# A change to a kernel

A Trainium2 kernel in raw Bass. Each change is traced through the code before it is run; then its result is given, and at the end why.

## The inputs

From the reference program:

~~~python
D_MODEL = 1024
BATCH = 1
SEQ = 1024
DEPTH = 2
DEC_BATCH = 8
DEC_SEQ = 16
PAST_LEN = 512
CHUNK = 64
QBLOCK = 128
EPS = 1e-6
NEG = -1e30
CONV_W = 256
CONV_K = 3
MLA_HEADS = 4
Q_LORA = 256
KV_LORA = 128
QK_NOPE = 128
QK_ROPE = 64
V_HEAD = 128
MLA_W = MLA_HEADS * V_HEAD
MLA_THETA = 10000.0
MLA_SCALE = (QK_NOPE + QK_ROPE) ** -0.5
SWA_HEADS = 4
SWA_KV_HEADS = 2
SWA_G = SWA_HEADS // SWA_KV_HEADS
SWA_HD = 64
SWA_W = SWA_HEADS * SWA_HD
WINDOW = 128
SWA_CACHE = WINDOW - CHUNK
SWA_THETA = 150000.0
D_MIX = CONV_W + MLA_W + SWA_W
IN_SIZES = (CONV_W, CONV_W, CONV_W, CONV_W,
            Q_LORA, KV_LORA, QK_ROPE, MLA_W,
            SWA_HEADS * SWA_HD, SWA_KV_HEADS * SWA_HD, SWA_KV_HEADS * SWA_HD, SWA_W)
D_IN = sum(IN_SIZES)
kernel_name = "hybrid_stream_conv_mla_swasink_step"
_drawn_inputs = setup_inputs
def setup_inputs(seed: int = 0) -> dict:
    key = jax.random.key(seed)
    ks = jax.random.split(key, 21)
    def nrm(k, shape, scale):
        return jax.random.normal(k, shape, jnp.float32) * scale
    return {
        "x_prompt": nrm(ks[0], (BATCH, SEQ, D_MODEL), 1.0),
        "x_sample": nrm(ks[1], (DEC_BATCH, DEC_SEQ, D_MODEL), 1.0),
        "c_prompt": nrm(ks[2], (BATCH, D_MODEL), 1.0),
        "c_sample": nrm(ks[3], (DEC_BATCH, D_MODEL), 1.0),
        "cache_conv": nrm(ks[4], (DEPTH, DEC_BATCH, CONV_K - 1, CONV_W), 1.0),
        "cache_mla_ckv": nrm(ks[5], (DEPTH, DEC_BATCH, PAST_LEN, KV_LORA), 1.0),
        "cache_mla_krope": nrm(ks[6], (DEPTH, DEC_BATCH, PAST_LEN, QK_ROPE), 1.0),
        "cache_swa_k": nrm(ks[7], (DEPTH, DEC_BATCH, SWA_CACHE, SWA_KV_HEADS, SWA_HD), 1.0),
        "cache_swa_v": nrm(ks[8], (DEPTH, DEC_BATCH, SWA_CACHE, SWA_KV_HEADS, SWA_HD), 1.0),
        "norm_g": 1.0 + nrm(ks[9], (DEPTH, D_MODEL), 0.05),
        "w_mod": nrm(ks[10], (DEPTH, D_MODEL, 3 * D_MODEL), D_MODEL ** -0.5),
        "b_mod": nrm(ks[11], (DEPTH, 3 * D_MODEL), 0.01),
        "w_in": nrm(ks[12], (DEPTH, D_MODEL, D_IN), D_MODEL ** -0.5),
        "conv_w": nrm(ks[13], (DEPTH, CONV_K, CONV_W), CONV_K ** -0.5),
        "q_norm_g": 1.0 + nrm(ks[14], (DEPTH, Q_LORA), 0.05),
        "kv_norm_g": 1.0 + nrm(ks[15], (DEPTH, KV_LORA), 0.05),
        "w_uq": nrm(ks[16], (DEPTH, Q_LORA, MLA_HEADS * (QK_NOPE + QK_ROPE)), Q_LORA ** -0.5),
        "w_ukv": nrm(ks[17], (DEPTH, KV_LORA, MLA_HEADS * (QK_NOPE + V_HEAD)), KV_LORA ** -0.5),
        "swa_sink": nrm(ks[18], (DEPTH, SWA_HEADS), 1.0),
        "w_out": nrm(ks[19], (DEPTH, D_MIX, D_MODEL), D_MIX ** -0.5),
        "final_norm_g": 1.0 + nrm(ks[20], (D_MODEL,), 0.05),
    }
def setup_inputs(seed=0):
    import zlib
    import numpy as np
    out = dict(_drawn_inputs(seed))
    spreads = {}
    factors = {'cache_mla_krope': 3.418, 'q_norm_g': 8.0, 'swa_sink': 8.0}
    for name, (base, spread) in spreads.items():
        noise = np.random.default_rng([zlib.crc32(name.encode()), seed]).standard_normal(out[name].shape)
        drawn = base * np.exp(spread * noise) if base else spread * noise
        out[name] = __import__('jax').numpy.asarray(drawn.astype(out[name].dtype))
    for name, factor in factors.items():
        out[name] = (out[name] * factor).astype(out[name].dtype)
    return out
~~~

## The kernel

This version passes the check below. Parts that the changes do not touch are left out, as marked.

~~~python
import numpy as np
import concourse.bass as bass
from concourse import mybir
F32 = mybir.dt.float32
F32R = mybir.dt.float32r
BF16 = mybir.dt.bfloat16
ACT = mybir.ActivationFunctionType
ALU = mybir.AluOpType
AX = mybir.AxisListType
P = 128
D = 1024
KD = D // P
DEPTH = 2
SEQ, NB, TS = 1024, 8, 16
NTOK = SEQ + NB * TS
# ... lines 16 to 35 left out
N_SHIFT_SCALE, N_GATE = 8, 4
# ... lines 37 to 57 left out
def plan_attention():
    groups, job, unit = [], 0, 0
    def add(kind, idx, jobs, keys):
# ... lines 61 to 66 left out
    for t in range(ST):
        add("swa_p", t, 1, [t - 1, t] if t else [t])
    add("swa_s", ST, HEADS, list(range(5)))
    for t in range(ST):
        add("mla_p", t, HEADS, list(range(t + 1)))
    for b in range(NB):
        add("mla_s", b, 1, list(range(5)))
# ... lines 74 to 99 left out
def plan_steps():
# ... lines 101 to 124 left out
    for gi, g in enumerate(GROUPS):
# ... lines 126 to 128 left out
        at = [len(units) * i // len(js) for i in range(len(js))]
# ... lines 130 to 136 left out
        for q, n in enumerate(units):
            if q == 0:
# ... lines 139 to 147 left out
                if gi in GATE_AT or gi in NEXT_AT:
                    put("mod", gi)
# ... lines 150 to 181 left out
    def __init__(self, nc, name, per, first=0):
        self.sem, self.per, self.name, self.first = nc.alloc_semaphore(name), per, name, first
    def at(self, layer, k):
        return layer * self.per + k + self.first
# ... lines 186 to 188 left out
    def link(self, ins, sig=None):
        sig = sig or self.own
# ... lines 191 to 193 left out
def build(nc, io):
    H_AT, X_AT, G_AT, RAW_AT, SPL_AT, TAB_AT, ZT_AT, SM_AT = (
        0, 73728, 115200, 152064, 168448, 184832, 194048, 203424)
    base = -(-nc.sbuf_base // 32) * 32
    def at(name, off, shape, dt=F32):
        return nc.alloc_sbuf_tensor_at(name, shape, dt, offset=base + off)
    h_hi = at("h_hi", H_AT, [P, KD, NTOK], F32R)
    h_lo = at("h_lo", H_AT + 36864, [P, KD, NTOK], F32R)
    x = at("x", X_AT, [P, KD, NTOK])
    vrows = at("vrows", X_AT + 36864, [V_ROWS, P])
    ccrow = at("ccrow", X_AT + 37376, [2 * NB, CONVW])
    cq = at("cq", X_AT, [P, 2, NTOK])
    ckvT = at("ckvT", X_AT + 9216, [P, NTOK])
    ckv = at("ckv", X_AT + 13824, [P, TILES, P])
    krT = at("krT", X_AT + 18432, [P, NTOK])
    sqT = at("sqT", X_AT + 23040, [P, 2, NTOK])
    skT = at("skT", X_AT + 32256, [P, NTOK])
    sv = at("sv", X_AT + 36864, [P, TILES, P])
    cache_at = [X_AT, X_AT + 4096, X_AT + 32256, X_AT + 23040, X_AT + 27136]
    raw_ckv = [at(f"raw_ckv{i}", a, [P, 4, P]) for i, a in enumerate(cache_at)]
    raw_kr = [at(f"raw_kr{i}", a + 2048, [P, 4, P]) for i, a in enumerate(cache_at)]
    mix = at("mix", G_AT, [P, KD, NTOK])
    tok = at("tok", G_AT, [P, TILES, D])
    raw = at("raw", RAW_AT, [P, 2, KD, 256])
# ... lines 218 to 225 stand in the diff
    kr_tok = at("kr_tok", SPL_AT + 12288, [P, TILES, 64])
    sk_tok = at("sk_tok", SPL_AT + 14592, [P, 2, P])
    crow = at("crow", SPL_AT, [1 + NB, D])
    frow = at("frow", SPL_AT + 8192, [KD, P])
    csil = at("csil", SPL_AT + 4096, [1 + NB, D])
    tab = at("tab", TAB_AT, [P, 2, NTOK])
    qas = at("qas", ZT_AT + 2048, [P, NB, 64])
    rot = at("rot", ZT_AT, [P, NTOK])
    svT = at("svT", ZT_AT + 4608, [P, NTOK])
    UW = 2 + SEQ + NB * (TS + 2)
    u = at("u", ZT_AT, [P, 2, UW])
    w_uqT = at("w_uqT", SPL_AT + 2048, [P, HEADS, 2 * P])
    mq = at("mq", SPL_AT + 8192, [P, 2, HEADS, P])
    probs_lo = at("probs_lo", H_AT, [P, 6, 1024])
    probs_hi = at("probs_hi", X_AT + 23040, [P, 2, 1024])
    qa = at("qa", H_AT + 24576, [P, HEADS, NTOK])
    qr = at("qr", H_AT + 43008, [P, 2, NTOK])
    pT = at("pT", H_AT + 52224, [P, 3, 512])
    oL = at("oL", H_AT + 58368, [P, 2, HEADS, P])
    ckvT_c = [at("ckvT_c0", H_AT + 62464, [P, 512]), at("ckvT_c1", H_AT + 66560, [P, 512])]
    krT_c = [at("krT_c0", H_AT + 64512, [P, 512]), at("krT_c1", H_AT + 68608, [P, 512])]
    sk_c = at("sk_c", H_AT + 66560, [P, 4, P])
    sv_c = at("sv_c", H_AT + 68608, [P, 4, P])
    skT_c = at("skT_c", H_AT + 70656, [P, 512])
    small = [SM_AT]
    def sm(name, shape, dt=F32):
        size = int(np.prod(shape[1:])) * (2 if dt == BF16 else 4)
        t = at(name, small[0], shape, dt)
        small[0] += -(-size // 32) * 32
        return t
    ident = sm("ident", [P, P])
    ones = sm("ones", [P, 1])
    mhalf = sm("mhalf", [P, TILES])
    vec = sm("vec", [P, V_ROWS])
# ... lines 260 to 271 stand in the diff
    rstdl = sm("rstdl", [P, 2, TILES])
    qrs = sm("qrs", [P, NB, 64])
    state_tok = at("state_tok", H_AT + 72704, [2 + 2 * NB, CONVW])
    smax = sm("smax", [P, SLOTS, HEADS])
    nmax = sm("nmax", [P, SLOTS, HEADS])
# ... lines 277 to 283 stand in the diff
    kr_lo = at("kr_lo", SPL_AT + 4608, [P, NTOK], F32R)
    qa_hi = [at(f"qa_hi{i}", a, [P, HEADS, P], F32R) for i, a in enumerate((ZT_AT, X_AT + 36864))]
    qa_lo = [at(f"qa_lo{i}", a, [P, HEADS, P], F32R) for i, a in enumerate((ZT_AT + 6656, X_AT + 38912))]
# ... lines 287 to 293 stand in the diff
    modw = at("modw", H_AT, [P, KD, 2 * D])
    xT = nc.dram_tensor("xT_scratch", (P, KD, NTOK), F32).ap()
    def sg(name, per=0, first=0):
        return Signal(nc, name, per, first)
    plans = {last: plan_loads(last) for last in (False, True)}
    w_in = [sg(f"weights_landed{s}", plans[False][2][s], 16) for s in range(2)]
    vec_in = sg("vectors_landed", 16 * 7, 16 * 7)
    tab_in = sg("rope_table_landed", 16 * 3, 16)
    swc_in = sg("swa_cache_landed", 32)
    mlc_in = [sg(f"mla_cache_landed{s}", 48 * len(range(s, NB, CACHE_SLOTS))) for s in range(CACHE_SLOTS)]
    x_in = [sg(f"residual_landed{s}", 16) for s in range(2)]
# ... lines 305 to 317 left out
    row_c = sg("modulation_row_copied", N_GATE + N_SHIFT_SCALE)
# ... lines 319 to 367 left out
    ct_T = sg("caches_turned", 1 + 2 * NB)
    ct_c = sg("caches_copied", 1 + 2 * NB)
# ... lines 370 to 373 left out
    s_const = sg("constants_landed")
    s_tok = [sg(f"tokens_landed{i}") for i in range(3)]
    s_modw = [sg(f"first_modulation_landed{i}") for i in range(4)]
    s_row = sg("first_modulation_rows_summed")
    s_rowc = sg("first_modulation_rows_copied")
    s_mod = sg("first_modulation_summed")
    s_modc = sg("first_modulation_copied")
    s_c = sg("c_landed")
    s_cs = sg("c_silu")
    s_cT = sg("c_turned")
    s_xT = sg("tokens_turned")
# ... lines 385 to 390 stand in the diff
    s_out = sg("y_stored")
    def zset(c):
        return psum[:, 3 * (c % 2):3 * (c % 2) + 3, 0:BLK]
    def b3(t):
        return t.rearrange("p (n t) -> p n t", t=BLK)
    def blk(n):
        return slice(n * BLK, (n + 1) * BLK)
    def spread(ap, n):
        return ap.unsqueeze(2).broadcast_to([ap.shape[0], ap.shape[1], n])
    def tile(t):
        return slice(t * P, (t + 1) * P)
    HALVES = (slice(0, 64), slice(64, 128))
    QUADS = [(0, 32), (32, 0), (64, 96), (96, 64)]
    def w_views(c, last):
        if c >= NIN:
            s = plans[last][1][("out", (c - NIN) // 2)]
            src = raw[:, s[0], :, (c % 2) * P:(c % 2 + 1) * P]
# ... lines 408 to 410 left out
        r = raw[:, s[0], :, :]
        if pair == KV_KR and c % 2 == 1:
            src = r[:, :, 128:192].unsqueeze(2).broadcast_to([P, KD, 2, 64])
# ... lines 414 to 419 left out
    def job_shape(j):
# ... lines 421 to 427 left out
        return HEADS * TS, 1, 640, False
    def s_view(j):
        rows, nh, w, _ = job_shape(j)
        s = psum[0:rows, 2 * (j % 2):2 * (j % 2) + 2, :].rearrange("p a b -> p (a b)")
# ... lines 432 to 437 left out
    def p_view(j):
        rows, nh, w, _ = job_shape(j)
        s = probs(j)[0:rows, :]
# ... lines 441 to 443 left out
    with nc.Block() as block:
        @block.sync
        def _(sp):
            sp.dma_start(ident[:], io["c_ident"]).then_inc(s_const.sem, 16)
            sp.dma_start(masks_f[:], io["c_masks"]).then_inc(s_const.sem, 16)
            sp.dma_start(crow[0:1, :], io["c_prompt"]).then_inc(s_c.sem, 16)
            sp.dma_start(crow[1:1 + NB, :], io["c_sample"]).then_inc(s_c.sem, 16)
# ... lines 451 to 455 left out
            def load_pair(layer, i, slot):
                c0, w = PAIRS[i]
                src = io["w_in"][layer].rearrange("(k p) n -> p k n", p=P)[:, :, c0:c0 + w]
                for ks in ((slice(4, 8), slice(0, 4)) if i == CV_H else (slice(0, KD),)):
                    sp.dma_start(raw[:, slot, ks, 0:w], src[:, ks]).then_inc(w_in[slot].sem, 16)
            def load_vectors(layer):
# ... lines 462 to 468 left out
                sp.dma_start(sink[:], io["swa_sink"][layer].unsqueeze(0).broadcast_to([P, HEADS]))\
                    .then_inc(vec_in.sem, 16)
            load_vectors(0)
            for k in range(KD):
                sp.dma_start(modw[:, k, :], io["w_mod"][0, tile(k), 0:2 * D]).then_inc(s_modw[k // 2].sem, 16)
# ... lines 474 to 479 left out
            def layer(L, last):
# ... lines 481 to 494 left out
                def load(x):
# ... lines 496 to 500 left out
                    if kind in ("gate", "next"):
                        lm, col = (L, 2 * D + 256 * i) if kind == "gate" else (L + 1, 256 * i)
                        src = io["w_mod"][lm].rearrange("(k p) n -> p k n", p=P)[:, :, col:col + 256]
                        for ks in ((slice(4, 8), slice(0, 4)) if col == 0 else (slice(0, KD),)):
                            sp.dma_start(raw[:, slot, ks], src[:, ks]).then_inc(sem, 16)
# ... lines 506 to 517 left out
                    else:
                        cols = slice(256 * i, 256 * i + 256)
                        src = io["w_out"][L, 0:768].rearrange("(k p) n -> p k n", p=P)[:, :, cols]
                        for kv in range(2):
                            src2 = io["w_out"][L, 768 + 128 * kv:896 + 128 * kv].rearrange(
                                "(g p) n -> p g n", g=2)[:, :, cols]
                            sp.dma_start(raw[HALVES[kv], slot, 6:8, :], src2).then_inc(sem, 16)
                        sp.dma_start(raw[:, slot, 0:6, :], src).then_inc(sem, 16)
# ... lines 526 to 559 left out
                todo = [(-1 if b < 2 else ST + 0.5 if b == 2 else FIRST_S - 1.5 if b < CACHE_SLOTS
                         else FIRST_S + b - CACHE_SLOTS + 0.5, cache, b) for b in range(NB)]
# ... lines 562 to 585 left out
            for t in range(TILES):
                sp.wait_ge(s_ya.sem, t + 1)
                sp.wait_ge(s_yv.sem, t + 1)
                dst = (io["y_sample"].rearrange("b t d -> (b t) d") if t == ST
                       else io["y_prompt"][0, tile(t), :])
                sp.dma_start(dst, tok[:, t, :]).then_inc(s_out.sem, 16)
            sp.wait_ge(s_out.sem, 16 * TILES)
            sp.wait_ge(outs.sem, outs.at(DEPTH, 0))
            sp.wait_ge(x_out.sem, x_out.at(DEPTH - 1, 0))
        @block.gpsimd
        def _(pool):
# ... lines 597 to 603 stand in the diff
                    lane.link(pool.tensor_tensor(mix[:, 0, :], mix[:, 0, :], mix[:, k, :], ALU.add), acc_x)
                pool.wait_ge(mean_x.sem, mean_x.at(lane.layer, 1))
                if before:
                    pool.wait_ge(bc_x.sem, bc_x.at(lane.layer, NBLK))
                pool.tensor_tensor(rstd[:], mean[:], mhalf[:], ALU.pow).then_inc(rstd_x.sem, 1)
            def layer(L, last):
                lane = Lane(pool, L)
                pool.wait_ge(z_act.sem, z_act.at(lane.layer, 2 * Q_LAT + 2))
                pool.tensor_tensor(mix[:, 1, :], mix[:, 1, :], mix[:, 5, :], ALU.add).then_inc(lat_acc.sem, 1)
                for i in range(2):
                    pool.wait_ge(lat_mean.sem, lat_mean.at(lane.layer, i + 1))
# ... lines 615 to 621 left out
        def _(pe):
# ... lines 623 to 632 left out
            def turn_vectors(lane):
                pe.wait_ge(vec_in.sem, vec_in.at(lane.layer, 16 * 7))
                pe.matmul(psum[:, 7, 0:V_ROWS], vrows[:], ident[0:V_ROWS, 0:V_ROWS], start=True, stop=True)
                for j in range(2):
                    mm = pe.transpose(psum[:, 7, 64 + 16 * j:80 + 16 * j], ccrow[:, tile(j)], ident[0:16, 0:16])
                mm.then_inc(small_T.sem, 1)
            def x_spread(lane, final=False):
                for n in range(NBLK):
                    if n == 0:
                        pe.wait_ge(rstd_x.sem, rstd_x.at(lane.layer, 0))
                    elif n == 1 and not final:
                        pe.wait_ge(small_v.sem, small_v.at(lane.layer, 0))
                    elif n == 2:
                        pe.wait_ge(scaled_x.sem, scaled_x.at(lane.layer, 2))
                    for i in range(3):
                        mm = pe.matmul(psum[:, 6 + n % 2, tile(i)],
                                       rstd[:, 3 * n + i:3 * n + i + 1].broadcast_to([P, P]),
# ... lines 650 to 656 stand in the diff
                for half in range(2):
                    n = 2 * t + half
                    if t >= 2:
                        pe.wait_ge((s_xa, s_xv)[half].sem, t - 1)
                    for k in range(4):
# ... lines 662 to 667 stand in the diff
            mm.then_inc(s_cT.sem, 1)
            pe.wait_ge(s_cT.sem, 3)
            before = Lane(pe, -1)
            turn_vectors(before)
            for k in range(KD):
                if k % 2 == 0:
                    pe.wait_ge(s_modw[k // 2].sem, 32)
                if k == 0:
# ... lines 676 to 682 stand in the diff
                if k == 5:
                    x_sums(before, 0)
                    x_sums(before, KD - 1)
# ... lines 686 to 693 stand in the diff
                lane = Lane(pe, L)
                plan = plans[last][1]
                def modulation(kind, i, sig):
# ... lines 697 to 704 stand in the diff
                    pe.wait_ge(z_dve.sem, z_dve.at(lane.layer, c - 1))
                    for n in range(NBLK):
                        for k in range(KD):
                            for i, (w, h) in enumerate(((w_hi, h_hi), (w_lo, h_hi), (w_hi, h_lo))):
                                mm = pe.matmul(psum[:, 3 * s + n, 0:BLK], w[s][:, k, :], h[:, k, blk(n)],
                                               start=(k == 0 and i == 0), stop=(k == KD - 1 and i == 2))
                    mm.then_inc(z_done.sem, 1)
                def first_chunks(c, base):
                    pe.wait_ge(lo_w.sem, lo_w.at(lane.layer, c + 2))
                    pe.wait_ge(z_dve.sem, z_dve.at(lane.layer, c))
                    def part(s, n, half):
# ... lines 716 to 720 left out
                    for n in range(NBLK - 1):
                        for half in range(2):
                            pe.wait_ge(lo_h.sem, lo_h.at(lane.layer, base + 2 * n + half + 1))
                            part(0, n, half)
                            part(1, n, half)
                    for half in range(2):
                        pe.wait_ge(lo_h.sem, lo_h.at(lane.layer, base + 2 * (NBLK - 1) + half + 1))
# ... lines 728 to 747 left out
                for n in range(3):
                    if n:
                        pe.wait_ge(svt_c.sem, svt_c.at(lane.layer, n))
                    for i in range(4 if n < 2 else 1):
                        mm = pe.transpose(psum[:, 7, tile(i)], svT[:, tile(4 * n + i)], ident[:])
# ... lines 753 to 756 left out
                for m in range(2 * NBLK):
# ... lines 758 to 761 left out
                    for t in range(3):
                        mm = pe.matmul(psum[:, 6 + m % 2, tile(t)],
                                       rstdl[:, i, 3 * n + t:3 * n + t + 1].broadcast_to([P, P]), ident[:],
# ... lines 765 to 767 left out
                def turned(n, parts):
# ... lines 769 to 772 left out
                    for out, in_, k in parts:
                        mm = pe.transpose(psum[0:out[0], 4 + n % 2, out[1]:out[1] + k], in_, ident[0:k, 0:k])
# ... lines 775 to 782 left out
                turned(5, [((2 + 2 * NB, P * j), state[:, j, :], P) for j in range(2)])
# ... lines 784 to 825 left out
                def cache(gi, part):
# ... lines 827 to 835 left out
                    for i in range(4):
                        mm = pe.transpose(psum[:, 7, tile(i)], src[:, i, :], ident[:])
# ... lines 838 to 841 left out
                def scores(j):
# ... lines 843 to 857 left out
                    elif g["kind"] == "swa_s":
# ... lines 859 to 861 left out
                        for a, b, keys in ((0, 512, skT_c[half, :]), (512, 640, skT[half, SEQ:NTOK])):
                            pe.matmul(out[:, a:b], sqT[half, i % 2, tile(ST)], keys, start=True, stop=False)
                            mm = pe.matmul(out[:, a:b], own8, block_mask[:, a:b], start=False, stop=True)
# ... lines 865 to 876 left out
                            for n, (q, k) in enumerate(((qa_hi[t % 2][:, i, :], ckv_hi), (qa_hi[t % 2][:, i, :], ckv_lo),
                                                        (qa_lo[t % 2][:, i, :], ckv_hi),
                                                        (qst[t % 2][:, i % 2, i // 2, :], kr_hi),
                                                        (qst[t % 2][:, i % 2, i // 2, :], kr_lo))):
                                pe.matmul(out[:, a:b], q, k[:, a:b], start=(n == 0), stop=(n == 4 and b < w))
                        mm = pe.matmul(out[:, w - CH:w], half_rows[0:1, :], band_mask[0:1, 256 - CH:256],
                                       start=False, stop=True)
                    else:
                        pe.wait_ge(ct_c.sem, ct_c.at(lane.layer, turned_for[gi]))
                        pe.wait_ge(qas_ok.sem, qas_ok.at(lane.layer, 2))
                        for a, e, kc, kr_ in ((0, 512, ckvT_c[t % 2][:], krT_c[t % 2][:]),
# ... lines 888 to 894 stand in the diff
                    g = UNIT_OF[n]
                    i = g["units"].index(n)
                    if n >= 2:
                        pe.wait_ge(pt_c[COPIER[n - 2]].sem, pt_c[COPIER[n - 2]].at(lane.layer, COPIES[n - 2]))
                    else:
                        pe.wait_ge(qa_c.sem, qa_c.at(lane.layer, HEADS * NBLK))
                    if i == 0:
                        pe.wait_ge(p_ok.sem, p_ok.at(lane.layer, g["jobs"][-1] + 1))
                    out = psum[:, 4 + n % 2, :]
                    if g["kind"] == "mla_s":
                        for k in range(5):
                            mm = pe.matmul(out[:, 64 * k:64 * k + 64], probs(g["jobs"][0])[0:64, tile(k)], ident[0:64, 0:64],
                                           start=True, stop=True)
                    else:
                        for h in range(HEADS):
# ... lines 910 to 913 left out
                            mm = pe.transpose(out[:, tile(h)], pr, ident[:])
# ... lines 915 to 954 left out
                rows = 0
                for what, i in STEPS:
# ... lines 957 to 965 left out
                        up_values(i)
                    elif what == "mod" and (i in GATE_AT or not last):
                        free_bank7()
                        if i in GATE_AT:
                            modulation("gate", GATE_AT[i], gate_mm)
                        else:
                            modulation("next", NEXT_AT[i], next_mm)
                        rows += 1
                        bank7[:] = [row_c, rows]
                    elif what == "modT" and (i in GATE_AT or not last):
                        pe.wait_ge(row_c.sem, row_c.at(lane.layer, rows))
# ... lines 977 to 983 stand in the diff
                chunks(NIN + 2, NCHUNK - 2)
                chunk(NCHUNK - 2, 0)
                pe.wait_ge(uv_ok.sem, uv_ok.at(lane.layer, TILES))
                if not last:
                    turn_vectors(lane)
                chunk(NCHUNK - 1, 1)
                x_sums(lane, 0)
                x_sums(lane, KD - 1)
            with pe.Fori(0, DEPTH - 1) as L:
                layer(L, False)
            layer(DEPTH - 1, True)
            x_spread(Lane(pe, DEPTH), final=True)
            for t in range(TILES):
                if t % 3 == 0:
                    pe.wait_ge(scaled_x.sem, scaled_x.at(DEPTH, 2 * (t // 3) + 2))
                for half in range(2):
                    if t >= 1:
                        pe.wait_ge((s_ya, s_yv)[half].sem, t)
                    for k in range(4):
                        mm = pe.transpose(psum[:, 2 * half, tile(k)], x[:, 4 * half + k, tile(t)], ident[:])
                    mm.then_inc(s_yT.sem, 1)
        @block.scalar
        def _(act):
# ... lines 1007 to 1020 left out
            def layer(L, last):
# ... lines 1022 to 1026 left out
                def rotate(src, pick, sig):
                    for i, (a, b) in enumerate(QUADS):
                        ins = act.activation(pick(rot[a:a + 32, :]), src[b:b + 32], ACT.Copy)
# ... lines 1030 to 1055 left out
                for n in range(NBLK):
                    width = BLK if n < NBLK - 1 else SEQ - (NBLK - 1) * BLK
                    cols = slice(n * BLK, n * BLK + width)
                    for half in range(2):
                        ks = slice(4 * half, 4 * half + 4)
                        act.wait_ge(scaled_x.sem, scaled_x.at(lane.layer, 2 * n + half + 1))
                        for k in range(4 * half, 4 * half + 4):
                            lane.link(act.activation(x[:, k, cols], x[:, k, cols], ACT.Identity,
                                                     bias=mod[:, 0, k, 0:1], scale=amul[:, k, 0:1]))
# ... lines 1065 to 1084 left out
                for n in range(9):
# ... lines 1086 to 1095 left out
                    elif n == 5:
                        out, in_ = state_tok[:], src[0:2 + 2 * NB, 0:CONVW]
# ... lines 1098 to 1141 left out
                def exps(j):
                    rows, nh, w, has_sink = job_shape(j)
# ... lines 1144 to 1148 left out
                    for h in range(nh):
                        ins = act.activation(p_view(j)[:, h, :], s_view(j)[:, h, :], ACT.Exp, bias=nmax[0:rows, s, h:h + 1],
                                             scale=scale, accum_out=psum_p[0:rows, s, h:h + 1])
# ... lines 1152 to 1154 left out
                def out(g):
# ... lines 1156 to 1161 left out
                    else:
# ... lines 1163 to 1165 left out
                        lane.link(act.activation(
                            oL[:, 0].rearrange("p (j a) t -> p a j t", a=2)[:, :, :, TS * b:TS * b + TS],
# ... lines 1168 to 1215 left out
                for n in range(NBLK):
                    for half in range(2):
                        ks = slice(4 * half, 4 * half + 4)
# ... lines 1219 to 1227 left out
                        act.wait_ge(z_dve.sem, z_dve.at(lane.layer, NIN + k + 1))
                        x_square(lane, k)
                assert last or lane.count[act_step.name] == ACT_STEPS
            with act.Fori(0, DEPTH - 1) as L:
                layer(L, False)
            layer(DEPTH - 1, True)
            act.wait_ge(sum_x.sem, sum_x.at(DEPTH, 0))
            for t in range(TILES):
                act.wait_ge(s_yT.sem, 2 * t + 1)
                act.activation(tok[:, t, 0:512], psum[:, 0, :], ACT.Copy).then_inc(s_ya.sem, 1)
        @block.vector
# ... lines 1239 to 1245 stand in the diff
            dve.tensor_scalar(csil[:], csil[:], 0.5, None, ALU.mult).then_inc(s_cs.sem, 1)
            for t in range(TILES):
                dve.wait_ge(s_xT.sem, 2 * t + 2)
# ... lines 1249 to 1255 stand in the diff
            def x_mean(lane):
                dve.wait_ge(sum_x.sem, sum_x.at(lane.layer, 1))
                lane.link(dve.tensor_scalar(mean[:], psum[:, 6, 0:TILES], 1.0 / D, EPS, ALU.mult, ALU.add), mean_x)
            def next_vectors(lane):
                dve.wait_ge(small_T.sem, small_T.at(lane.layer, 1))
                lane.link(dve.tensor_copy(vec[:], psum[:, 7, 0:V_ROWS]), small_v)
                lane.link(dve.tensor_copy(convc[:], psum[:, 7, 64:96].rearrange("p (j c) -> p j c", j=2)), small_v)
                dve.wait_ge(vec_in.sem, vec_in.at(lane.layer, 16 * 7))
                lane.link(dve.tensor_scalar(nsink[:], sink[:], -1.0, None, ALU.mult))
            def next_modulation(lane):
                both = mod[:, 0:2].rearrange("p a k c -> p (a k) c")
                lane.link(dve.tensor_tensor(both, both, spread(vec[:, V_BMOD:V_BMOD + 16], 1 + NB), ALU.add))
                lane.link(dve.scalar_tensor_tensor(amul[:], mod[:, 1], 1.0, spread(vec[:, V_G:V_G + KD], 1 + NB),
                                                   ALU.add, ALU.mult), mod_v)
            def x_scale(lane, n, half):
                dve.wait_ge(bc_x.sem, bc_x.at(lane.layer, n + 1))
                xb = x[:, 4 * half:4 * half + 4, blk(n)]
                lane.link(dve.tensor_tensor(xb, xb, psum[:, 6 + n % 2, 0:BLK].unsqueeze(1).broadcast_to([P, 4, BLK]),
                                            ALU.mult), scaled_x)
            before = Lane(dve, -1, dve_before)
            next_vectors(before)
# ... lines 1277 to 1283 stand in the diff
            dve.wait_ge(s_modc.sem, 1)
            next_modulation(before)
            dve.sem_inc(z_dve.sem, 1)
            def layer(L, last):
                lane = Lane(dve, L, dve_step)
                tt = lambda *a, sig=None: lane.link(dve.tensor_tensor(*a), sig)
                stt = lambda *a, sig=None: lane.link(dve.scalar_tensor_tensor(*a), sig)
                ts = lambda *a, sig=None: lane.link(dve.tensor_scalar(*a), sig)
                cp = lambda *a, sig=None: lane.link(dve.tensor_copy(*a), sig)
                def split_w(c):
                    _, src, view = w_views(c, last)
                    dve.wait_ge(hi_w.sem, hi_w.at(lane.layer, c + 1))
                    if c >= 2:
                        dve.wait_ge(z_done.sem, z_done.at(lane.layer, c - 1))
                    tt(view(w_lo[c % 2]), src, view(w_hi[c % 2]).bitcast(F32), ALU.subtract, sig=lo_w)
                def rope(out, z, c_, s_, r, sig):
                    tt(out, z, c_, ALU.mult)
                    tt(r, r, s_, ALU.mult)
                    tt(out, out, r, ALU.add, sig=sig)
                def per_sample(ap):
                    return ap[:, SEQ:NTOK].rearrange("p (b t) -> p b t", t=TS)
# ... lines 1305 to 1307 left out
                xs = x[:, :, SEQ:NTOK].rearrange("p k (b t) -> p k b t", t=TS)
                def each(ap):
                    return ap.unsqueeze(3).broadcast_to([P, KD, NB, TS])
                def lo(n, half, src, base=0):
                    ks = slice(4 * half, 4 * half + 4)
                    dve.wait_ge(hi_h.sem, hi_h.at(lane.layer, base + 2 * n + half + 1))
# ... lines 1314 to 1320 left out
                tt(xs, xs, each(mod[:, 0, :, 1:]), ALU.add, sig=h_smp)
                for half in range(2):
                    lo(NBLK - 1, half, x)
                for c in range(NIN):
# ... lines 1325 to 1335 left out
                    elif pair == SK_SV and j == 1:
                        cp(b3(svT[:]), z, sig=z_dve)
                    elif pair in (KV_KR, SK_SV, S_Q):
# ... lines 1339 to 1342 left out
                        tt(out, out, rot[:], ALU.add, sig=roped)
                    elif pair in (S_G, M_G0, M_G1):
                        k = {S_G: 6, M_G0: 2, M_G1: 4}[pair] + j
                        stt(b3(mix[:, k, :]), b3(mix[:, k, :]), 1.0, z, ALU.add, ALU.mult, sig=z_dve)
                    elif pair == CV_H:
                        dve.wait_ge(lat_sum.sem, lat_sum.at(lane.layer, 1))
                        cp(b3(mix[:, j, :]), z, sig=z_dve)
                    elif pair == CV_C:
                        up, us = u[:, j, 0:2 + SEQ], u[:, j, 2 + SEQ:].rearrange("p (b t) -> p b t", t=TS + 2)
# ... lines 1352 to 1355 left out
                        cp(us[:, :, 0:2], convc[:, j, :].rearrange("p (b t) -> p b t", t=2))
# ... lines 1357 to 1359 left out
                        tt(us[:, :, 2:], z[:, 2, SEQ - 2 * BLK:].rearrange("p (b t) -> p b t", t=TS), per_sample(y),
                           ALU.mult, sig=z_dve)
                        for i in range(3):
                            w = vec[:, V_CONV + 2 * i + j:V_CONV + 2 * i + j + 1]
                            for out, in_ in ((y[:, 0:SEQ], up[:, i:i + SEQ]), (per_sample(y), us[:, :, i:i + TS])):
                                if i == 0:
                                    ts(out, in_, w, None, ALU.mult)
                                else:
                                    stt(out, in_, w, out, ALU.mult, ALU.add)
                        cp(state[:, j, 0:2], up[:, SEQ:SEQ + 2])
                        cp(state[:, j, 2:].rearrange("p (b t) -> p b t", t=2), us[:, :, TS:TS + 2])
                    elif pair == CV_B:
                        tt(b3(mix[:, j, :]), z, b3(mix[:, j, :]), ALU.mult, sig=z_dve)
                    else:
                        r = (rot, svT)[j]
                        stt(b3(r[:]), b3(r[:]), 1.0, z, ALU.add, ALU.mult, sig=z_dve)
                        stt(mix[:, j, :], r[:], 0.5, mix[:, j, :], ALU.mult, ALU.mult, sig=conv_ok if j else None)
                    if c == 2 * SPLIT_AFTER - 1:
                        dve.wait_ge(lat_sum.sem, lat_sum.at(lane.layer, 1))
                        for i, width in enumerate((128, 256)):
                            ts(meanl[:, i, :], psum[:, 6, 16 * i:16 * i + TILES], 1.0 / width, EPS, ALU.mult, ALU.add,
                               sig=lat_mean)
                    if c == 2 * SPLIT_AFTER + 1:
                        for i in range(2):
                            for n in range(NBLK):
# ... lines 1385 to 1389 left out
                                else:
                                    tt(cq[:, :, blk(n)], cq[:, :, blk(n)], r.unsqueeze(1).broadcast_to([P, 2, BLK]),
# ... lines 1392 to 1394 left out
                for k in range(2):
                    dve.wait_ge(mq_mm.sem, mq_mm.at(lane.layer, k + 1))
                    cp(mq[:, k], psum[:, 6 + k, :].rearrange("p (h c) -> p h c", h=HEADS), sig=mq_c)
# ... lines 1398 to 1402 left out
                for a, half in enumerate(HALVES):
                    ins = dve.tensor_copy(
                        qrs[half, :, 32 * a:32 * a + 32].rearrange("p b (j t) -> p b j t", j=2),
                        qr[half, :, SEQ:NTOK].rearrange("p j (b t) -> p b j t", t=TS))
                    lane.link(ins, qrs_ok if a else None)
                dve.wait_ge(qa_c.sem, qa_c.at(lane.layer, HEADS * NBLK))
                for a in range(2):
                    cp(qas[:, :, 32 * a:32 * a + 32].rearrange("p b (j t) -> p b j t", j=2),
                       qa[:].rearrange("p (j a) t -> p a j t", a=2)[:, a, :, SEQ:NTOK]
                       .rearrange("p j (b t) -> p b j t", t=TS), sig=qas_ok)
                def maxima(j):
                    rows, nh, w, has_sink = job_shape(j)
                    s = slot_of(j)
                    dve.wait_ge(score.sem, score.at(lane.layer, j + 1))
                    lane.link(dve.tensor_reduce(smax[0:rows, s, 0:nh], s_view(j), AX.X, ALU.max))
                    if not has_sink:
                        ts(nmax[0:rows, s, 0:nh], smax[0:rows, s, 0:nh], -MLA_SCALE, None, ALU.mult, sig=negmax)
# ... lines 1420 to 1422 left out
                    tt(esink[:, s, 0:nh], nmax[:, s, 0:nh], sink[:, h0:h0 + nh], ALU.add, sig=negmax)
                def normalise(j):
                    rows, nh, w, has_sink = job_shape(j)
                    s = slot_of(j)
                    dve.wait_ge(expd.sem, expd.at(lane.layer, j + 1))
                    total = psum_p[0:rows, s, 0:nh]
                    if has_sink:
                        tt(total, total, esink[:, s, 0:nh], ALU.add)
                    lane.link(dve.reciprocal(rinv[0:rows, s, 0:nh], total))
                    if nh == 1:
                        ts(p_view(j)[:, 0, :], p_view(j)[:, 0, :], rinv[0:rows, s, 0:1], None, ALU.mult, sig=p_ok)
# ... lines 1434 to 1445 left out
                for what, i in STEPS:
# ... lines 1447 to 1464 left out
                    elif what == "copy" and COPIER[i] == 1:
# ... lines 1466 to 1469 left out
                        cp(pT[:, i % 3, 0:w], psum[:, 5, 0:w], sig=pt_c[1])
                    elif what == "out" and GROUPS[i]["kind"][:3] == "swa":
                        gate_swa(GROUPS[i])
                    elif what == "up":
                        n_uv += 1
                        dve.wait_ge(uv_mm.sem, uv_mm.at(lane.layer, n_uv))
                        gate_mla(n_uv - 1)
                    elif what == "mod" and (i in GATE_AT or not last):
                        if i in GATE_AT:
                            dve.wait_ge(gate_mm.sem, gate_mm.at(lane.layer, GATE_AT[i] + 1))
                        else:
# ... lines 1481 to 1487 stand in the diff
                        sums = psum[:, 7, 0:2 * (1 + NB)].rearrange("p (k c) -> p k c", k=2)
                        if i in GATE_AT:
                            m = GATE_AT[i]
                            tt(mod[:, 2, 2 * m:2 * m + 2], sums,
                               spread(vec[:, V_BMOD + 16 + 2 * m:V_BMOD + 18 + 2 * m], 1 + NB), ALU.add, sig=gate_c)
                        else:
                            m = NEXT_AT[i]
                            cp(mod[:, m // 4, 2 * (m % 4):2 * (m % 4) + 2], sums, sig=next_c)
                for n in range(NBLK):
                    for half in range(2):
                        lo(n, half, mix, 2 * NBLK)
                for c in range(NIN, NCHUNK):
# ... lines 1500 to 1505 left out
                    gate = mod[:, 2, k, 0:1]
                    xk = x[:, k, :]
                    two = xk[:, 0:2 * BLK].rearrange("p (n t) -> p n t", t=BLK)
                    stt(two, z[:, 0:2, :], gate, two, ALU.mult, ALU.add)
                    stt(xk[:, 2 * BLK:SEQ], z[:, 2, 0:SEQ - 2 * BLK], gate, xk[:, 2 * BLK:SEQ], ALU.mult, ALU.add)
                    tmp = rot[:, 0:P].rearrange("p (b t) -> p b t", t=TS)
                    tt(tmp, z[:, 2, SEQ - 2 * BLK:].rearrange("p (b t) -> p b t", t=TS), spread(mod[:, 2, k, 1:], TS),
                       ALU.mult)
                    tt(per_sample(xk), per_sample(xk), tmp, ALU.add, sig=z_dve)
# ... lines 1515 to 1518 left out
                assert last or lane.count[dve_step.name] == DVE_STEPS
# ... lines 1520 to 1529 left out
            dve.wait_ge(sum_x.sem, sum_x.at(DEPTH, 0))
            for t in range(TILES):
                dve.wait_ge(s_yT.sem, 2 * t + 2)
                dve.tensor_copy(tok[:, t, 512:1024], psum[:, 2, :]).then_inc(s_yv.sem, 1)
_OUTS = [("y_prompt", (1, 1024, 1024)), ("y_sample", (8, 16, 1024)),
         ("conv_state_prompt", (2, 1, 2, 256)), ("conv_state_sample", (2, 8, 2, 256)),
         ("mla_ckv_prompt", (2, 1, 1024, 128)), ("mla_ckv_sample", (2, 8, 16, 128)),
         ("mla_krope_prompt", (2, 1, 1024, 64)), ("mla_krope_sample", (2, 8, 16, 64)),
         ("swa_k_prompt", (2, 1, 64, 2, 64)), ("swa_k_sample", (2, 8, 16, 2, 64)),
         ("swa_v_prompt", (2, 1, 64, 2, 64)), ("swa_v_sample", (2, 8, 16, 2, 64))]
_INS = ["x_prompt", "x_sample", "c_prompt", "c_sample", "cache_conv", "cache_mla_ckv", "cache_mla_krope",
# ... lines 1541 to 1550 stand in the diff
        masks[b, 128:768] = np.where(own, 0, NEG)
    masks[0, 768:832] = 1
    masks[1, 832:896] = 1
    masks[0, 896:896 + 64] = NEG
    masks[0, 896 + 192:1152] = NEG
    masks[1, 896:896 + 128] = NEG
    pos = np.concatenate([np.arange(1024), np.tile(512 + np.arange(16), 8)]).astype(np.float32)
    rope = np.zeros((2, 128, 2, 1152), np.float32)
    for i, theta in enumerate((10000.0, 150000.0)):
        inv = np.float32(theta) ** (-np.arange(32, dtype=np.float32) / np.float32(32))
        ang = (pos[None, :] * inv[:, None]).astype(np.float32)
        cos, sin = np.cos(ang), np.sin(ang)
        rope[i, :, 0] = np.tile(cos, (4, 1))
        rope[i, :, 1] = np.concatenate([-sin, sin, -sin, sin])
    return {"c_ident": np.eye(128, dtype=np.float32), "c_masks": masks,
            "c_rope": rope}
def kernel(**inputs):
# ... lines 1568 to 1571 left out
    named = {n: np.ascontiguousarray(inputs[n]) for n in _INS}
# ... lines 1573 to 1581 left out
~~~

## The check

Each version is built for the chip and then run in the instruction-level simulator with its race detector on. The run must end, and the outputs must be finite and agree with the reference within bounds. A version can fail by a data race, a semaphore race, a deadlock, NaN or inf, wrong values, a read of memory that it has not written, or a refusal by the build. The simulator fills memory that was never written with NaN and refuses most reads of bytes that still belong to an earlier tile.

## Change 1, to the kernel above

~~~diff
--- before.py
+++ after.py
@@ -218,8 +218,8 @@
     w_hi = [at(f"w_hi{s}", SPL_AT + 8192 * s, [P, KD, P], F32R) for s in range(2)]
     w_lo = [at(f"w_lo{s}", SPL_AT + 8192 * s + 4096, [P, KD, P], F32R) for s in range(2)]
     w_uq = at("w_uq", RAW_AT + 8192, [P, 2, 768])
-    modrow0 = at("modrow0", H_AT + 65536, [1 + NB, 2 * D])
-    modrow = at("modrow", H_AT + 72704, [1 + NB, 256])
+    modrow0 = at("modrow0", H_AT + 65536, [P, 512])
+    modrow = at("modrow", H_AT + 72704, [P, 256])
     w_uv = at("w_uv", ZT_AT + 4608, [P, HEADS, P])
     w_ukT = at("w_ukT", SPL_AT + 6144, [P, HEADS, P])
     w_ukv = at("w_ukv", RAW_AT, [P, HEADS, 256])
@@ -260,12 +260,13 @@
     convc = sm("convc", [P, 2, 2 * NB])
     mod = sm("mod", [P, 3, KD, 1 + NB])
     amul = sm("amul", [P, KD, 1 + NB])
-    cT = sm("cT", [P, KD, 1 + NB])
+    cT = sm("cT", [P, KD, 32])
+    pick = sm("pick", [P, 1 + NB])
     fing = sm("fing", [P, KD])
     sink = sm("sink", [P, HEADS])
     nsink = sm("nsink", [P, HEADS])
     state = sm("state", [P, 2, 2 + 2 * NB])
-    masks = sm("masks", [8, 128 + 640 + 128 + 256 + 512], BF16)
+    masks = sm("masks", [8, 128 + 640 + 128 + 256], BF16)
     mean = sm("mean", [P, TILES])
     rstd = sm("rstd", [P, TILES])
     meanl = sm("meanl", [P, 2, TILES])
@@ -277,7 +278,7 @@
     esink = sm("esink", [P, SLOTS, HEADS])
     psum_p = sm("psum_p", [P, SLOTS, HEADS])
     rinv = sm("rinv", [P, SLOTS, HEADS])
-    assert base + small[0] <= nc.sbuf_usable_end, small[0]
+    assert base + small[0] <= nc.sbuf_usable_end, (base + small[0], nc.sbuf_usable_end)
     ckv_hi = at("ckv_hi", TAB_AT, [P, NTOK], F32R)
     ckv_lo = at("ckv_lo", TAB_AT + 4608, [P, NTOK], F32R)
     kr_hi = at("kr_hi", SPL_AT, [P, NTOK], F32R)
@@ -287,7 +288,6 @@
     qst = [at(f"qst{i}", a, [P, 2, 2, P], F32R) for i, a in enumerate((SPL_AT + 9216, H_AT + 70656))]
     qr_lo = at("qr_lo", SPL_AT + 11264, [P, 2, P], F32R)
     masks_f = at("masks_f", ZT_AT, [8, masks.shape[1]])
-    own64 = masks[:, 1152:1664]
     own8, block_mask, half_rows, band_mask = (masks[:, 0:128], masks[:, 128:768], masks[:, 768:896],
                                               masks[:, 896:1152])
     psum = nc.alloc_psum_tensor("psum", [P, 8, 512], F32)
@@ -385,6 +385,7 @@
     s_xa = sg("tokens_copied_by_scalar")
     s_xv = sg("tokens_copied_by_vector")
     s_cst = sg("constants_made")
+    s_pick = sg("strip_picker_made")
     s_yT = sg("y_turned")
     s_ya = sg("y_copied_by_scalar")
     s_yv = sg("y_copied_by_vector")
@@ -597,7 +598,8 @@
             pool.memset(ones[:], 1.0).then_inc(s_cst.sem, 1)
             pool.memset(mhalf[:], -0.5).then_inc(s_cst.sem, 1)
             pool.memset(qrs[:], 0.0).then_inc(s_cst.sem, 1)
-            pool.wait_ge(s_cst.sem, 4)
+            pool.memset(cT[:], 0.0).then_inc(s_cst.sem, 1)
+            pool.wait_ge(s_cst.sem, 5)
             def x_rstd(lane, before):
                 for k in range(1, KD - 1):
                     pool.wait_ge(sq_x.sem, sq_x.at(lane.layer, k + 1))
@@ -650,7 +652,7 @@
                                        ident[:], start=True, stop=True)
                     mm.then_inc(bc_x.sem, 1)
             pe.wait_ge(s_const.sem, 32)
-            pe.wait_ge(s_cst.sem, 4)
+            pe.wait_ge(s_cst.sem, 5)
             bank = 0
             for t in range(TILES):
                 pe.wait_ge(s_tok[min(t // 4, 2)].sem, 16)
@@ -662,6 +664,7 @@
                         mm = pe.transpose(psum[:, n % 4, tile(k)], tok[:, t, tile(4 * half + k)], ident[:])
                     mm.then_inc(s_xT.sem, 1)
             pe.wait_ge(s_cs.sem, 3)
+            pe.wait_ge(s_pick.sem, 3)
             for k in range(KD):
                 mm = pe.transpose(psum[:, 5, 16 * k:16 * k + 1 + NB], csil[:, tile(k)], ident[0:1 + NB, 0:1 + NB])
             mm = pe.transpose(psum[:, 5, 256:256 + KD], frow[:], ident[0:KD, 0:KD])
@@ -676,7 +679,7 @@
                     pe.wait_ge(s_xa.sem, TILES)
                     pe.wait_ge(s_xv.sem, TILES)
                 for i in range(4):
-                    mm = pe.matmul(psum[0:1 + NB, i, :], cT[:, k, :], modw[:, k, 512 * i:512 * i + 512],
+                    mm = pe.matmul(psum[32 * i:32 * i + 32, i, :], cT[:, k, :], modw[:, k, 512 * i:512 * i + 512],
                                    start=(k == 0), stop=(k == KD - 1))
                     if k == KD - 1:
                         mm.then_inc(s_row.sem, 1)
@@ -686,8 +689,9 @@
             for i in range(2 * KD):
                 if i % 4 == 0:
                     pe.wait_ge(s_rowc.sem, i // 4 + 1)
-                mm = pe.matmul(psum[:, 4, i * (1 + NB):(i + 1) * (1 + NB)], modrow0[:, tile(i)],
-                               ident[0:1 + NB, 0:1 + NB], start=True, stop=True)
+                rows = slice(32 * (i // 4), 32 * (i // 4) + 32)
+                mm = pe.matmul(psum[:, 4, i * (1 + NB):(i + 1) * (1 + NB)], modrow0[rows, tile(i % 4)],
+                               ident[rows, 32 * (i // 4):32 * (i // 4) + 1 + NB], start=True, stop=True)
             mm.then_inc(s_mod.sem, 1)
             pe.sem_inc(z_done.sem, 1)
             def layer(L, last):
@@ -697,8 +701,9 @@
                     s, count = plan[(kind, i)]
                     pe.wait_ge(w_in[s].sem, w_in[s].at(lane.layer, count))
                     for k in range(KD):
-                        mm = pe.matmul(psum[0:1 + NB, 7, 0:256], cT[:, k, :], raw[:, s, k, :],
-                                       start=(k == 0), stop=(k == KD - 1))
+                        strip = slice(32 * (k % 4), 32 * (k % 4) + 32)
+                        mm = pe.matmul(psum[strip, 7, 0:256], cT[:, k, :], raw[:, s, k, :],
+                                       start=(k < 4), stop=(k >= 4))
                     mm.then_inc(sig.sem, 1)
                 def chunk(c, s):
                     pe.wait_ge(lo_w.sem, lo_w.at(lane.layer, c + 1))
@@ -888,7 +893,7 @@
                                               (512, 640, ckvT[:, SEQ:NTOK], krT[:, SEQ:NTOK])):
                             pe.matmul(out[0:64, a:e], qas[:, t, :], kc, start=True, stop=False)
                             mm = pe.matmul(out[0:64, a:e], qrs[:, t, :], kr_, start=False, stop=(a == 0))
-                        mm = pe.matmul(out[0:64, 512:640], own64[:, 64 * t:64 * t + 64], block_mask[:, 512:640],
+                        mm = pe.matmul(out[0:64, 512:640], own8[:, TS * t:TS * t + 1].broadcast_to([NB, 64]), block_mask[:, 512:640],
                                        start=False, stop=True)
                     mm.then_inc(score.sem, 1)
                 def turn_probs(n):
@@ -977,7 +982,7 @@
                         free_bank7()
                         for j in range(2):
                             mm = pe.matmul(psum[:, 7, j * (1 + NB):(j + 1) * (1 + NB)], modrow[:, tile(j)],
-                                           ident[0:1 + NB, 0:1 + NB], start=True, stop=True)
+                                           pick[:], start=True, stop=True)
                         mm.then_inc(row_T.sem, 1)
                         bank7[:] = [gate_c, GATE_AT[i] + 1] if i in GATE_AT else [next_c, NEXT_AT[i] + 1]
                 first_chunks(NIN, 2 * NBLK)
@@ -1239,7 +1244,12 @@
         def _(dve):
             dve.wait_ge(s_const.sem, 32)
             dve.tensor_copy(masks[:], masks_f[:]).then_inc(s_cst.sem, 1)
-            dve.wait_ge(s_cst.sem, 4)
+            dve.wait_ge(s_cst.sem, 5)
+            dve.tensor_tensor(pick[:], ident[:, 0:1 + NB], ident[:, 32:33 + NB], ALU.add).then_inc(s_pick.sem, 1)
+            for strip in range(2, 4):
+                dve.wait_ge(s_pick.sem, strip - 1)
+                dve.tensor_tensor(pick[:], pick[:], ident[:, 32 * strip:32 * strip + 1 + NB], ALU.add)\
+                    .then_inc(s_pick.sem, 1)
             dve.wait_ge(s_cs.sem, 1)
             dve.scalar_tensor_tensor(csil[:], csil[:], 1.0, crow[:], ALU.add, ALU.mult).then_inc(s_cs.sem, 1)
             dve.wait_ge(s_cs.sem, 2)
@@ -1249,7 +1259,7 @@
                 dve.tensor_copy(x[:, 4:8, tile(t)], psum[:, (2 * t + 1) % 4, :].rearrange("p (k t) -> p k t", k=4))\
                     .then_inc(s_xv.sem, 1)
             dve.wait_ge(s_cT.sem, 1)
-            dve.tensor_copy(cT[:], psum[:, 5, 0:P].rearrange("p (k c) -> p k c", k=KD)[:, :, 0:1 + NB])\
+            dve.tensor_copy(cT[:, :, 0:1 + NB], psum[:, 5, 0:P].rearrange("p (k c) -> p k c", k=KD)[:, :, 0:1 + NB])\
                 .then_inc(s_cT.sem, 1)
             dve.tensor_copy(fing[:], psum[:, 5, 256:256 + KD]).then_inc(s_cT.sem, 1)
             dve.wait_ge(s_cT.sem, 3)
@@ -1277,7 +1287,8 @@
             x_mean(before)
             for i in range(4):
                 dve.wait_ge(s_row.sem, i + 1)
-                dve.tensor_copy(modrow0[:, 512 * i:512 * i + 512], psum[0:1 + NB, i, :]).then_inc(s_rowc.sem, 1)
+                rows = slice(32 * i, 32 * i + 32)
+                dve.tensor_copy(modrow0[rows, :], psum[rows, i, :]).then_inc(s_rowc.sem, 1)
             dve.wait_ge(s_mod.sem, 1)
             dve.tensor_copy(mod[:, 0:2].rearrange("p a k c -> p (a k c)"), psum[:, 4, 0:16 * (1 + NB)])\
                 .then_inc(s_modc.sem, 1)
@@ -1481,7 +1492,7 @@
                             dve.wait_ge(next_mm.sem, next_mm.at(lane.layer, NEXT_AT[i] + 1))
                         if GATE_AT.get(i) == 0:
                             dve.wait_ge(outs.sem, outs.at(lane.layer, 16 * N_STORES))
-                        cp(modrow[:], psum[0:1 + NB, 7, 0:256], sig=row_c)
+                        cp(modrow[:], psum[:, 7, 0:256], sig=row_c)
                     elif what == "modT" and (i in GATE_AT or not last):
                         turned_rows += 1
                         dve.wait_ge(row_T.sem, row_T.at(lane.layer, turned_rows))
@@ -1541,10 +1552,9 @@
         "cache_swa_k", "cache_swa_v", "norm_g", "w_mod", "b_mod", "w_in", "conv_w", "q_norm_g", "kv_norm_g",
         "w_uq", "w_ukv", "swa_sink", "w_out", "final_norm_g"]
 def constants():
-    masks = np.zeros((8, 1664), np.float32)
+    masks = np.zeros((8, 1152), np.float32)
     for b in range(8):
         masks[b, 16 * b:16 * b + 16] = 1
-        masks[b, 1152 + 64 * b:1152 + 64 * b + 64] = 1
         own = np.zeros(640, bool)
         own[64 * b:64 * b + 64] = True
         own[512 + 16 * b:512 + 16 * b + 16] = True
~~~

### Trace

1. The hunks, in order.
- a. `modrow0` becomes [P, 512] at H_AT+65536; `modrow` becomes [P, 256] at H_AT+72704.
- b. `cT` grows to [P, KD, 32]; new `pick` [P, 9]; `masks` loses 512 bf16 columns.
- c. Assert message only.
- d. `own64` removed; `masks_f` narrows with `masks`.
- e. New semaphore `s_pick`.
- f. Pool: `memset(cT)`, `s_cst` target 4 to 5.
- g. PE waits `s_cst` 5 and `s_pick` 3.
- h. First modulation matmuls write `psum[32*i:32*i+32, i, :]`.
- i. The 16 turning matmuls into bank 4 read `modrow0[rows, tile(i % 4)]` and a diagonal block of `ident`.
- j. `modulation` writes four strips of bank 7, `start=(k < 4)`.
- k. The mla_s mask matmul takes a broadcast column of `own8`.
- l. modT multiplies `modrow` by `pick`.
- m. DVE builds `pick`, fills `cT[:, :, 0:9]`, copies strips to `modrow0`, copies all of bank 7 columns 0:256 to `modrow`.
- n. Host `masks` narrows to 1152 columns.

2. Space. `cT` goes from 288 to 1024 bytes (+736), `pick` takes 36 rounded to 64, and `masks` drops from 3328 to 2304 (−1024). The net is −224 bytes, so the assert is easier to meet. `modrow0` spans H_AT+65536 to 67584, just past `modw` (65536 bytes) and shorter than the old 8192. `modrow` keeps 1024 bytes a partition but now covers 128 partitions. Do the new partitions hit a live tensor? `state_tok` shares the address on partitions 0 to 17, and `h_lo` covers it. The first copy waits `outs.at(lane.layer, 16 * N_STORES)`. Whether that count includes the `state_tok` store is in lines left out. `skT_c` and `qst[1]` end at 70656+2048 = 72704. The `h_lo` writes of the output stage come after the `STEPS` loop on DVE; their link to the last modT read is DVE's wait on `row_T`.

3. `s_cst`. Printed increments: `ones`, `mhalf`, `qrs`, `cT` on Pool, `masks` on DVE. That is 5, against 4 before, and all three waits ask for the full 5. Is the zero fill of `cT` ordered before the DVE write of `cT[:, :, 0:1 + NB]`? `dve.wait_ge(s_cst.sem, 5)` stands earlier in the DVE stream. PE reads all 32 columns after `pe.wait_ge(s_cT.sem, 3)` and its own wait on 5, so columns 9 to 31 hold zero.

4. `pick`. The first add reads `ident[:, 0:9]` and `ident[:, 32:41]` after `s_const` 32 and raises `s_pick` to 1. Strip 2 waits 1, adds columns 64:73, gives 2. Strip 3 waits 2, adds 96:105, gives 3. Each read-after-write has its semaphore, both inputs start at partition 0, and DVE is the only incrementer. `pick[p, c]` is 1 for p = c, 32+c, 64+c, 96+c. PE's wait for 3 depends only on constants, so no cycle forms.

5. Hunk h. For i = 0..3 the output is [32, 512] at partitions 0, 32, 64, 96 in banks 0..3. The operands `cT[:, k, :]` [128, 32] and `modw` [128, 512] start at partition 0, so these are column tiles of one row tile, in separate banks. DVE waits `s_row` i+1 and copies bank i strip i while PE may still write bank i+1. Bank and quadrant both differ. All 32 rows are written, rows 9 to 31 with zero.

6. Hunk j. k = 0..3 open strips 0..3 of bank 7; k = 4..7 add onto strips 0..3. Does the start at k = 1 wipe strip 0's group? The Trainium skill, "PSUM — Partial Sum Buffer", states that a first matmul clears the written-bits only on the quadrants it writes, and that groups in different quadrants of a bank are independent. Each strip is exactly one quadrant, so strip q holds c·W[q] + c·W[q+4]. The same page allows different column tiles into one bank together. All 128 partitions, columns 0:256, are written before `cp(modrow[:], psum[:, 7, 0:256])`, which waits on `gate_mm` or `next_mm`.

7. Hunk l. out[m, c] = Σp `modrow`[p, 128j+m]·`pick`[p, c], which sums row c of the four strips: all eight k. The shapes are [128, 128] by [128, 9] into columns 0:9 and 9:18. The other rows are finite zeros, so no NaN enters through 0·x. fp32 regrouping changes only rounding.

8. Hunk k. `own8[b, 16t]` is 1 only for b = t, since `masks[b, 16*b:16*b+16] = 1`. Broadcast to [8, 64] it equals the old `own64[:, 64t:64t+64]`. For t = 7 the column is 112, inside 128. A zero-step stationary operand in bf16 is new. Sixty-four columns is below the full 128 that fast weight load needs, and no rule against it can be cited either way, so a small build doubt stays open. The host array, `masks_f` and `masks` all have 1152 columns.

9. Hunk i, values. i = 0: rows 0:32, `modrow0[0:32, 0:128]`, `ident[0:32, 0:9]`, output columns 0:9. i = 5: rows 32:64, tile 1, `ident[32:64, 32:41]`, columns 45:54; this is modulation column 512+128 = 128·5. i = 15: rows 96:128, tile 3, `ident[96:128, 96:105]`, columns 135:144. The indices match the old layout, and both operands start on the same partition. Every matmul has start and stop on disjoint columns, so clearing bits loses nothing.

10. Hunk i, ordering. The operands now start at partitions 0, 32, 64, 96 with K = 32. The Trainium skill, "TensorE: Matmul & The Clock Gate", states that the row tile follows the operands' start partition and that matmuls in distinct row groups run concurrently. All sixteen write `psum[:, 4, ...]`, all four quadrants of bank 4. Before the change all used row tile 0. Does anything hold matmul 4 until matmul 3 has finished? The only wait between them is `pe.wait_ge(s_rowc.sem, i // 4 + 1)`. `s_rowc` 2 comes from DVE's copy of bank 1, which waits only `s_row` 2, raised by the k = 7 matmul before this loop. It carries nothing about matmuls 0 to 3. The only increment is `mm.then_inc(s_mod.sem, 1)` after i = 15. The PSUM page states that different row tiles cannot access one bank at once, that software must synchronise them, and that such writes raise the collision at four or more fp32 columns; these have nine. In-order start and end still lets them overlap. The pairs (3, 4), (7, 8) and (11, 12) are unordered writes to one bank and quadrant from different row tiles.

11. Weighing. Semaphore counts, space, written bytes and values close in steps 2 to 9. Lesser doubts are a build refusal of the bf16 broadcast or the partition-96 tiles, and the unprinted ordering around `modrow`. The missing order in step 10 is in the printed lines on every schedule and is met in the prologue, before any layer. The remaining uncertainty is whether the detector treats queue order on TensorE as sufficient. The forecast is a PSUM bank conflict in bank 4, first between matmuls 3 and 4.

Verdict before the run: it fails with a data race (chance of passing: 30 in 100).

### Result

The version failed with a data race.

~~~text
PsumBankConflict: PSUM bank conflict (core 0): PE WRITE(psum) and the earlier PE WRITE(psum) both use PSUM bank 4, partitions 0-31, and nothing orders them: the earlier instruction is PE instruction #138 and engine PE is only synchronized with PE instructions through #132. PSUM collision: two Tensor Engine matmuls from different row tiles (stationary operands at SBUF partitions 0 and 32, tiling mode 32x128) write the same PSUM bank quadrant (partitions 0-127 and 0-127) without ordering. The PE array runs different row tiles of one tiling mode concurrently; on trn2 this is NRT error 1004 (PSUM_COLLISION) at 4 or more fp32 columns per matmul and silently wrong sums at 1-2 columns.
Prior Instruction I-712 :  PE Matmult out=[dt.float32@psum_set+2075:[[4096, 128], [1, 9]]] in=[dt.float32@ident_109_set:[[128, 32], [1, 9]], dt.float32@modrow0_79_set+384:[[512, 32], [1, 128]]] start_tensor_calc=True stop_tensor_calc=True tile_size=(32, 128) tile_position=(0, 0) 
Current Instruction I-714 :  PE Matmult wait:S[first_modulation_rows_copied]>=2 out=[dt.float32@psum_set+2084:[[4096, 128], [1, 9]]] in=[dt.float32@ident_109_set+4128:[[128, 32], [1, 9]], dt.float32@modrow0_79_set+16384:[[512, 32], [1, 128]]] start_tensor_calc=True stop_tensor_calc=True tile_size=(32, 128) tile_position=(32, 0) 
~~~

## Trying a fix

Step 10 found this: I-712 (PE #138, stationary `modrow0` partition 0) and I-714 (partition 32, waiting `first_modulation_rows_copied` >= 2) are matmuls 3 and 4 in bank 4, PE known only through #132. One full row tile over zero-padded strips, after all four copies, supplies order.

~~~diff
--- before.py
+++ after.py
@@ -688,9 +688,8 @@
                     x_sums(before, KD - 1)
             for i in range(2 * KD):
-                if i % 4 == 0:
-                    pe.wait_ge(s_rowc.sem, i // 4 + 1)
-                rows = slice(32 * (i // 4), 32 * (i // 4) + 32)
-                mm = pe.matmul(psum[:, 4, i * (1 + NB):(i + 1) * (1 + NB)], modrow0[rows, tile(i % 4)],
-                               ident[rows, 32 * (i // 4):32 * (i // 4) + 1 + NB], start=True, stop=True)
+                if i == 0:
+                    pe.wait_ge(s_rowc.sem, 4)
+                mm = pe.matmul(psum[:, 4, i * (1 + NB):(i + 1) * (1 + NB)], modrow0[:, tile(i % 4)],
+                               ident[:, 32 * (i // 4):32 * (i // 4) + 1 + NB], start=True, stop=True)
             mm.then_inc(s_mod.sem, 1)
             pe.sem_inc(z_done.sem, 1)
~~~

All sixteen matmuls now use one 128-row tile, so queue order suffices in bank 4. The identity columns select strip i // 4; the other strips contribute finite zeros, because the wait for 4 covers every copy and each copy writes all 32 rows. The four copies depend only on earlier matmuls, so no cycle forms. Space is unchanged. The bf16 broadcast in the mla_s mask and unprinted ordering around `modrow` could still fail later, but a pass is likelier. Chance of passing: 80 in 100.

The patched version passed the check.

The run confirms that one row tile closes the conflict and that nothing else in the change fails the check; the patched version was not run on a chip. The patch cures the fault. It gives up turning strip 0 while later strips are still being copied. The forecast's "no cycle forms" rests partly on lines left out: `x_mean(before)` stands before the copies in the DVE stream and waits on `sum_x`, whose increment is not printed.

## Why change 1 failed

The rule comes from the Trainium skill, "PSUM — Partial Sum Buffer": different row tiles may not write one bank at once, and software must synchronise them. In the kernel before the change every such matmul read `modrow0` and `ident` from partition 0, so all shared one row tile and queue order was enough. By that page a chip raises the collision error at four or more fp32 columns if the writes overlap (not run on a chip).

The trace in hindsight. The forecast was right. Step 10 decided it, and the run bore it out. Step 2 rested on left-out lines for the ordering of `modrow` against `state_tok`. Step 8 left the zero-step bf16 operand open. The patched version keeps both, so the check accepts them; their behaviour on a chip is not known. The failure itself settles that the detector does not accept TensorE queue order across row tiles of one tiling mode in one bank quadrant. The build did not refuse the partition-96 tiles. The trace named no second fault, and the patched version met none.

To carry over. When a change makes matmul operands start at different partitions (0, 32, 64, 96), list the PSUM bank and quadrants each one writes.
